# A change to a kernel

A Trainium2 kernel in raw Bass. Each change is traced through the code before it is run; then its result is given, and at the end why.

## The inputs

From the reference program:

~~~python
D_MODEL = 1024
BATCH = 1
SEQ = 1024
DEPTH = 1
N_MEM = 256
D_MIX = D_MODEL
D_RNN = D_MIX // 2
RNN_HEADS = 8
RNN_HEAD_DIM = D_RNN // RNN_HEADS
CONV_WIDTH = 4
LRU_C = 8.0
D_POOL = D_MIX // 4
POOL_WINDOWS = (2, 4, 8, 16)
POOL_GROUPS = len(POOL_WINDOWS)
POOL_GROUP_DIM = D_POOL // POOL_GROUPS
MAX_WINDOW = max(POOL_WINDOWS)
D_XATTN = D_MIX // 4
XATTN_HEADS = 4
XATTN_HEAD_DIM = D_XATTN // XATTN_HEADS
D_IN = 2 * D_RNN + D_POOL + D_XATTN
N_EXPERTS = 32
TOP_K = 4
D_FF = D_MODEL
SWIGLU_ALPHA = 1.702
SWIGLU_LIMIT = 7.0
MOE_BLOCK = 128
RMS_EPS = 1e-6
kernel_name = "hymba_rglru_pool_memxattn_moe"
_drawn_inputs = setup_inputs
def setup_inputs(seed: int = 0) -> dict:
    key = jax.random.key(seed)
    ks = jax.random.split(key, 24)
    f32 = jnp.float32
    L = DEPTH
    def nrm(k, shape, scale):
        return jax.random.normal(k, shape, f32) * scale
    a_c = jax.random.uniform(ks[9], (L, D_RNN), f32, 0.9, 0.999)
    a0 = a_c ** (1.0 / LRU_C)
    lru_lambda = jnp.log(a0) - jnp.log1p(-a0)
    return {
        "x": nrm(ks[0], (BATCH, SEQ, D_MODEL), 1.0),
        "mem": nrm(ks[1], (BATCH, N_MEM, D_MODEL), 1.0),
        "norm_mix_g": 1.0 + nrm(ks[2], (L, D_MODEL), 0.02),
        "w_in": nrm(ks[3], (L, D_MODEL, D_IN), D_MODEL ** -0.5),
        "conv_w": nrm(ks[4], (L, CONV_WIDTH, D_RNN), CONV_WIDTH ** -0.5),
        "conv_b": nrm(ks[5], (L, D_RNN), 0.01),
        "w_rg_a": nrm(ks[6], (L, RNN_HEADS, RNN_HEAD_DIM, RNN_HEAD_DIM), RNN_HEAD_DIM ** -0.5),
        "b_rg_a": nrm(ks[7], (L, D_RNN), 0.01),
        "w_rg_i": nrm(ks[8], (L, RNN_HEADS, RNN_HEAD_DIM, RNN_HEAD_DIM), RNN_HEAD_DIM ** -0.5),
        "b_rg_i": nrm(ks[10], (L, D_RNN), 0.01),
        "lru_lambda": lru_lambda,
        "w_pool": nrm(ks[11], (L, POOL_GROUPS, POOL_GROUP_DIM, POOL_GROUP_DIM), POOL_GROUP_DIM ** -0.5),
        "pool_scale": 1.0 + nrm(ks[12], (L, D_POOL), 0.1),
        "mem_norm_g": 1.0 + nrm(ks[13], (L, D_MODEL), 0.02),
        "w_mem_kv": nrm(ks[14], (L, D_MODEL, 2 * D_XATTN), D_MODEL ** -0.5),
        "w_out": nrm(ks[15], (L, D_MIX, D_MODEL), D_MIX ** -0.5),
        "norm_ffn_g": 1.0 + nrm(ks[16], (L, D_MODEL), 0.02),
        "w_router": nrm(ks[17], (L, D_MODEL, N_EXPERTS), D_MODEL ** -0.5),
        "b_router": nrm(ks[18], (L, N_EXPERTS), 0.01),
        "w_gu": nrm(ks[19], (L, N_EXPERTS, D_MODEL, 2 * D_FF), D_MODEL ** -0.5),
        "b_gu": nrm(ks[20], (L, N_EXPERTS, 2 * D_FF), 0.01),
        "w_down": nrm(ks[21], (L, N_EXPERTS, D_FF, D_MODEL), D_FF ** -0.5),
        "b_down": nrm(ks[22], (L, N_EXPERTS, D_MODEL), 0.01),
        "final_norm_g": 1.0 + nrm(ks[23], (D_MODEL,), 0.02),
    }
def setup_inputs(seed=0):
    import zlib
    import numpy as np
    out = dict(_drawn_inputs(seed))
    spreads = {}
    factors = {'b_rg_a': 52.001,
     'b_rg_i': 31.595,
     'mem_norm_g': 4.605,
     'b_gu': 8.0,
     'b_down': 8.0,
     'final_norm_g': 8.448,
     'b_router': 2.97}
    for name, (base, spread) in spreads.items():
        noise = np.random.default_rng([zlib.crc32(name.encode()), seed]).standard_normal(out[name].shape)
        drawn = base * np.exp(spread * noise) if base else spread * noise
        out[name] = __import__('jax').numpy.asarray(drawn.astype(out[name].dtype))
    for name, factor in factors.items():
        out[name] = (out[name] * factor).astype(out[name].dtype)
    return out
~~~

## The kernel

This version passes the check below. Parts that the changes do not touch are left out, as marked.

~~~python
import math
import concourse.bass as bass
import numpy as np
from concourse import mybir
from contextlib import ExitStack
F32 = mybir.dt.float32
F32R = mybir.dt.float32r
I32 = mybir.dt.int32
U32 = mybir.dt.uint32
ALU = mybir.AluOpType
ACT = mybir.ActivationFunctionType
AX = mybir.AxisListType
P = 128
SEQ, D = 1024, 1024
TT, KT = SEQ // P, D // P
HALF = 512
N_MEM = 256
MT = N_MEM // P
D_RNN, D_POOL, D_XATTN = 512, 256, 256
D_IN = 2 * D_RNN + D_POOL + D_XATTN
RT, PT_ = D_RNN // P, D_POOL // P
CONV = 4
POOL_WINDOWS = (2, 4, 8, 16)
PAD = max(POOL_WINDOWS)
HEADS, HD = 4, 64
E, TOPK = 32, 4
FF = D
EPS = 1e-6
# ... lines 29 to 31 left out
TAIL, TAILS = 32, 2
# ... lines 33 to 38 left out
ROWS = SEQ + DUMP
# ... lines 40 to 43 left out
RING = 6
LAST = 3
BIAS_ROWS = 4
V_CONVW, V_CONVB, V_BA, V_BI, V_LAM, V_PS, V_GMIX, V_GMEM, V_N = 0, 16, 20, 24, 28, 32, 34, 42, 50
# ... lines 48 to 52 left out
def mixer_phase(nc, dram, scratch, shared):
    ctx = ExitStack()
    with ctx:
# ... lines 56 to 60 left out
        def split_in(name, shape, of, byte=0):
            return nc.alloc_sbuf_tensor_at(name, shape, F32R, offset=start[of] + byte)
        def sem(name):
            return ctx.enter_context(nc.semaphore(name))
        raw, utab, ps, ident = shared["raw_all"], shared["utab"], shared["ps"], shared["ident"]
        def bank(i, n=1):
            return ps[:, i:i + n, :]
        rows = sb("rows", [P, 3, D])
        hi_part = sb("hi_part", [P, KT, SEQ], F32R)
        lo_part = split_in("lo_part", [P, KT, SEQ], "raw")
        mixedT = sb("mixedT", [P, KT, SEQ])
# ... lines 72 to 79 left out
        u_pad, r_pad, i_pad = c_tile(0), c_tile(1), c_tile(2)
        uc, a_t, m_t, g_t = c_tile(3), c_tile(4), c_tile(5), c_tile(6)
        x2 = [c_tile(0)[:, 0:D], c_tile(1)[:, 0:D]]
        h2 = [c_tile(2)[:, 0:D], c_tile(3)]
        h2T = [c_tile(4).rearrange("p (k t) -> p k t", k=KT), c_tile(5).rearrange("p (k t) -> p k t", k=KT)]
        g2_row = c_tile(6)
        region_d = sb("region_d", [P, KT * 2 * D_XATTN + KT * N_MEM])
# ... lines 87 to 93 left out
        kT = sb("kT", [P, 2, N_MEM])
        v_sb = sb("v_sb", [P, MT, D_XATTN])
        lower = sb("lower", [P, P])
        ones = sb("ones", [P, P])
        blockdiag = sb("blockdiag", [P, 10, P])
        vrows = sb("vrows", [64, P])
        vec = sb("vec", [P, V_N])
        small = sb("small", [P, 64])
# ... lines 102 to 108 left out
        b_gu_raw = sb("b_gu_raw", [P, 2, HALF])
# ... lines 110 to 120 stand in the diff
        pool_d = m_t
# ... lines 122 to 128 left out
        onehot = sb("onehot", [P, TOPK, E])
        picked = sb("picked", [P, TOPK, E])
# ... lines 131 to 133 left out
        slotf = sb("slotf", [P, TOPK])
# ... lines 135 to 162 stand in the diff
        ucol_done, utab_ready = sem("ucol_done"), sem("utab_ready")
        x_hi_done, w_in_scaled, w_in_hi_done, w_in_lo_done = (sem(n) for n in ("x_hi_done", "w_in_scaled", "w_in_hi_done", "w_in_lo_done"))
        w_out_hi_done, w_out_lo_done, mixed_hi_done, mixed_lo_done = (
# ... lines 166 to 182 stand in the diff
        def w_in_parts(n):
# ... lines 184 to 203 left out
        def _(sp):
            def load_rows(item):
                if item < TT or item >= NORMED:
                    t = item if item < TT else item - NORMED
# ... lines 208 to 214 stand in the diff
                             dram["w_in"][0].rearrange("(k p) n -> p k n", p=P)[:, :, c * P:(c + 1) * P])\
# ... lines 216 to 228 stand in the diff
                sp.dma_start(b_gu_raw[32 * q:32 * q + E, 0, :], b_gu[:, c * HALF:(c + 1) * HALF]).then_inc(b_gu_in, 16)
                sp.dma_start(b_gu_raw[32 * q:32 * q + E, 1, :].rearrange("e (g n) -> e g n", g=2),
                             b_gu.rearrange("e (g q n) -> e g q n", g=2, q=4)[:, :, q, :]).then_inc(b_gu_in, 16)
            for n in range(3, NPROJ):
                sp.wait_ge(w_in_lo_done, n - 2)
                load_w_in(n)
                if n == 5:
                    sp.wait_ge(b_gu_hi_done, 1)
                    sp.wait_ge(b_gu_lo_done, 1)
                    for q in range(4):
                        rows_of = scratch["bias"][:, q].rearrange("e (m s) n -> e m s n", s=2)
                        sp.dma_start(rows_of[:, :, 0, :], b_gu_hi[32 * q:32 * q + E, :, :].bitcast(F32)).then_inc(bias_set, 16)
# ... lines 241 to 247 stand in the diff
            load_w_out(5)
            sp.wait_ge(w_in_lo_done, N_Q + 1)
# ... lines 250 to 255 stand in the diff
            for item in range(NORMED, NORMED + 3):
                load_rows(item)
            for t in range(TT):
                sp.wait_ge(h2_done, t + 1)
                sp.dma_start(scratch["acc"][t * P:(t + 1) * P, :], x2[t % 2]).then_inc(stored[t % 2], 16)
                sp.dma_start(scratch["h2"][t * P:(t + 1) * P, :], h2[t % 2]).then_inc(stored[t % 2], 16)
                if t + 3 < TT:
                    sp.wait_ge(x2_done, t + 1)
# ... lines 264 to 274 left out
        def _(pool):
# ... lines 276 to 297 left out
            pool.iota(iota_p[:, :], [[0, 1]], base=0, channel_multiplier=1,
                      allow_small_or_imprecise_dtypes=True).then_inc(consts, 1)
            pool.iota(tokid[:, :], [[P, TT]], base=0, channel_multiplier=1).then_inc(consts, 1)
            for j in range(PT_):
                pool.iota(inv_w[:, j, :], [[1, PAD]], base=1, channel_multiplier=0,
# ... lines 303 to 310 stand in the diff
                pool.dma_start(blockdiag[0:HD, first:first + n, 0:HD], pairs[0]).then_inc(bd_in, 16)
                pool.dma_start(blockdiag[HD:P, first:first + n, HD:P], pairs[1]).then_inc(bd_in, 16)
            pool.wait_ge(vec_done, 1)
            def scale(n):
                pool.wait_ge(w_in_in[n % 3], ring_value(n, 3))
                nc.gpsimd.tensor_tensor(w_in_sb[:, n % 3, :, :], w_in_sb[:, n % 3, :, :],
                                        vec[:, V_GMIX:V_GMIX + KT].unsqueeze(2).broadcast_to([P, KT, P]), ALU.mult)\
                    .then_inc(w_in_scaled, 1)
# ... lines 319 to 330 left out
            bias = shared["bias_rows"]
# ... lines 332 to 338 left out
            mine = pick_in[:, 1, :].rearrange("p (q s) -> p q s", q=4)
# ... lines 340 to 352 left out
                        in_=entry[:, t, j, :], in_offset=None).then_inc(scattered, 16)
# ... lines 354 to 377 stand in the diff
                    act.wait_ge(b_gu_lo_done, 1)
                    act.wait_ge(bias_set, 16 * 8)
                elif n >= 2:
                    act.wait_ge(proj_ready, 2 * (n - 1))
# ... lines 382 to 422 stand in the diff
                    act.wait_ge(rnn_done, c)
                nc.scalar.activation(r_f, bank(4, 2).rearrange("p b n -> p (b n)"), ACT.Sigmoid,
                                     bias=vec[:, V_BA + c:V_BA + c + 1]).then_inc(sig_done, 1)
                nc.scalar.activation(i_f, bank(6, 2).rearrange("p b n -> p (b n)"), ACT.Sigmoid,
                                     bias=vec[:, V_BI + c:V_BI + c + 1]).then_inc(sig_done, 1)
# ... lines 428 to 430 left out
            def root_of(c):
                act.wait_ge(neg_done, c + 1)
                nc.scalar.activation(r_f, r_f, ACT.Sqrt).then_inc(mult_done, 1)
            def q_evac(j, h):
# ... lines 435 to 450 stand in the diff
                    nc.scalar.activation(mixedT[:, RT + j, h * HALF:(h + 1) * HALF], bank(6 + h)[:, 0, :], ACT.Copy,
                                         scale=vec[:, V_PS + j:V_PS + j + 1]).then_inc(pool_done, 1)
# ... lines 453 to 460 left out
            def exps(t):
                act.wait_ge(nmax_done, t + 1)
                if t >= 2:
                    act.wait_ge(pT_ready, t - 1)
                mx = mx_of[:, t % 2]
# ... lines 466 to 472 stand in the diff
                act.wait_ge(w_out_in[group], 64 if group == 0 else 32)
                if h == 0:
                    act.wait_ge(proj_ready, q_ready(1, 0))
# ... lines 476 to 479 left out
                cols = slice(h * HALF, (h + 1) * HALF)
                nc.scalar.activation(hi_part[:, k, cols], w_out_row[k][:, cols], ACT.Copy).then_inc(w_out_hi_done, 1)
            def mixed_hi_part(t, ks):
# ... lines 483 to 492 left out
                if t >= 2:
                    act.wait_ge(out_ready, t - 1)
                nc.scalar.activation(mixed_hi[t % 2][:, ks, :], mixedT[:, ks, t * P:(t + 1) * P], ACT.Copy).then_inc(mixed_hi_done, 1)
# ... lines 496 to 529 stand in the diff
            pool_out(0)
# ... lines 531 to 554 left out
            def gate_exp(t):
                act.wait_ge(top_done, t + 1)
                nc.scalar.activation(gexp[:, :], top8[:, 0:TOPK], ACT.Exp, bias=small[:, 48:49],
                                     accum_out=small[:, 49:50]).then_inc(gexp_done, 1)
# ... lines 559 to 568 left out
            for t in range(TT):
                shared_attention(t)
                if t:
                    h2T_evac(t - 1)
# ... lines 573 to 581 stand in the diff
        @block.vector
        def _(dve):
            steps = [0]
            def link(ins):
                steps[0] += 1
                ins.then_inc(dve_step, 1)
                dve.wait_ge(dve_step, steps[0])
            V = nc.vector
# ... lines 590 to 616 stand in the diff
                V.tensor_tensor(w_lo, w_in_sb[:, n % 3, :, :], w_hi.bitcast(F32), ALU.subtract).then_inc(w_in_lo_done, 1)
            def scale(n):
                dve.wait_ge(w_in_in[n % 3], ring_value(n, 3))
                V.tensor_tensor(w_in_sb[:, n % 3, :, :], w_in_sb[:, n % 3, :, :],
                                vec[:, V_GMIX:V_GMIX + KT].unsqueeze(2).broadcast_to([P, KT, P]), ALU.mult).then_inc(w_in_scaled, 1)
            def mixed_lo_part(t, i):
# ... lines 623 to 630 left out
                V.tensor_tensor(mixed_lo[t % 2][:, ks, :], mixedT[:, ks, t * P:(t + 1) * P], mixed_hi[t % 2][:, ks, :].bitcast(F32),
                                ALU.subtract).then_inc(mixed_lo_done, 1)
# ... lines 633 to 659 stand in the diff
            link(V.tensor_tensor(s_, z, t_, ALU.mult))
# ... lines 661 to 676 left out
            def conv(c):
                dve.wait_ge(u_done, 2 * c + 2)
                tap = [vec[:, V_CONVW + w * RT + c:V_CONVW + w * RT + c + 1] for w in range(CONV)]
                link(V.tensor_scalar(uc, u_pad[:, PAD:PAD + SEQ], tap[CONV - 1], vec[:, V_CONVB + c:V_CONVB + c + 1],
                                     ALU.mult, ALU.add))
                for w in range(CONV - 1):
                    ins = V.scalar_tensor_tensor(uc, u_pad[:, U0 + w:U0 + w + SEQ], tap[w], uc, ALU.mult, ALU.add)
                    if w < CONV - 2:
# ... lines 685 to 696 stand in the diff
                dve.wait_ge(conv_done, c + 1)
                link(V.tensor_tensor(i_f, i_f, uc, ALU.mult))
                dve.wait_ge(tanh_done, 2 * c + 2)
                link(V.scalar_tensor_tensor(m_t, a_t, 1.0, m_t, ALU.add, ALU.mult))
# ... lines 701 to 707 left out
                link(V.tensor_tensor_scan(m_t, a_t, i_f, 0.0, ALU.mult, ALU.add))
                dve.wait_ge(gelu_done, 2 * c + 2)
                if c == RT - 1:
# ... lines 711 to 720 stand in the diff
                if j:
                    dve.wait_ge(d_done, j)
                src, width = pooled[j], 1
                bufs = [r_pad, i_pad]
                n_all = 1 if j == 0 else 3
                for k in range(n_all):
# ... lines 727 to 729 left out
                    src, width = dst, 2 * width
# ... lines 731 to 742 left out
            def largest(t):
                dve.wait_ge(s_ready, t + 1)
                mx = mx_of[:, t % 2]
                if t >= 2:
# ... lines 747 to 753 stand in the diff
                link(V.reciprocal(mx[:, 3, :], mx[:, 2, :]))
                V.tensor_tensor(prob[:, t % 2], prob[:, t % 2], mx[:, 3, :].unsqueeze(2).broadcast_to([P, HEADS, N_MEM]),
                                ALU.mult).then_inc(prob_done, 1)
            def o_evac(t):
                dve.wait_ge(o_ready, t + 1)
                if t == 0:
                    dve.wait_ge(proj_ready, 2 * NPROJ)
                V.tensor_copy(mixedT[:, RT + PT_:KT, t * P:(t + 1) * P], bank(attention_bank(t))[:, 0, 0:2 * P].rearrange("p (c t) -> p c t", c=2)).then_inc(o_done, 1)
# ... lines 762 to 777 stand in the diff
                V.scalar_tensor_tensor(h2[i], x2[i], rs2[:, i:i + 1], g2_row, ALU.mult, ALU.mult).then_inc(h2_done, 1)
            def pick(t):
                dve.wait_ge(logits_ready, t + 1)
                link(V.tensor_tensor(logits[:, :], bank(6)[:, 0, 0:E], b_r_row[:, :], ALU.add))
# ... lines 782 to 788 left out
            def place(t):
# ... lines 790 to 801 left out
                link(V.tensor_reduce(slotf[:, :], picked[:, :, :], AX.X, ALU.add))
                V.tensor_copy(sloti[:, t, :], slotf[:, :]).then_inc(slot_done, 1)
            def w_out_lo(k, h):
                dve.wait_ge(w_out_hi_done, h * KT + k + 1)
# ... lines 806 to 813 stand in the diff
# ... lines 814 to 875 left out
            link(V.tensor_copy(utab[0:1, :], bank(6)[0:1, 0, :]))
        @block.tensor
        def _(pe):
# ... lines 879 to 891 stand in the diff
                if n == 0:
                    pe.wait_ge(xT_done, 2 * 4 * (h + 1))
# ... lines 894 to 900 stand in the diff
                for k in ks:
                    T.matmul(acc, w_hi[:, k, :], hi_part[:, k, cols], start=(k == 0), stop=False)
                    T.matmul(acc, w_hi[:, k, :], lo_part[:, k, cols], start=False, stop=False)
                    last = T.matmul(acc, w_lo[:, k, :], hi_part[:, k, cols], start=False, stop=(k == KT - 1))
                    if k == KT - 1:
                        last.then_inc(proj_ready, 1)
                    elif n == NPROJ - 1 and h == 1 and k == RT - 1:
                        last.then_inc(x_free, 1)
# ... lines 909 to 924 stand in the diff
                                 memnT[:, k, :], start=(k == 0), stop=(k == KT - 1))
                for m in range(MT):
# ... lines 927 to 930 left out
            def gates(c):
                pe.wait_ge(conv_done, c + 1)
                pe.wait_ge(bd_in, 16 * 6)
                if c:
# ... lines 935 to 941 stand in the diff
                last.then_inc(gates_ready, 1)
# ... lines 943 to 950 stand in the diff
# ... lines 951 to 958 left out
            def scores(t):
# ... lines 960 to 968 left out
                for h in range(HEADS):
                    half = slice((h % 2) * HD, (h % 2 + 1) * HD)
# ... lines 971 to 1098 left out
    at = bass.ds(expert, 1) if not isinstance(expert, int) else slice(expert, expert + 1)
    slot, signal = shared["raw"](p % RING), shared["raw_in"][p % RING]
# ... lines 1101 to 1107 left out
def expert_phase(nc, dram, scratch, shared, out):
    ctx = ExitStack()
    with ctx:
        def sb(name, shape, dt=F32):
            return ctx.enter_context(nc.sbuf_tensor(name, shape, dt))
        def sem(name):
            return ctx.enter_context(nc.semaphore(name))
        utab, ps, raw_in, ident = shared["utab"], shared["ps"], shared["raw_in"], shared["ident"]
# ... lines 1116 to 1131 left out
        bias = sb("bias", [P, HALF], F32R)
# ... lines 1133 to 1150 left out
        square = hid[:, :, :].rearrange("p h n -> p (h n)")
# ... lines 1152 to 1154 left out
        ssq, msq, root, inv, normed, out_done, token_done = (
            sem(n) for n in ("ssq", "msq", "root", "inv", "normed", "out_done", "token_done"))
# ... lines 1157 to 1162 left out
        xT_ready, xT_hi_done, xT_lo_done = (sem(n) for n in ("xT_ready2", "xT_hi_done", "xT_lo_done"))
# ... lines 1164 to 1169 left out
        held = {e: sem(f"held_{e}") for e in ("sp", "pool")}
        block = ctx.enter_context(nc.Block("experts"))
        GATE_UP = (0, 2 * HALF, HALF, 3 * HALF)
# ... lines 1173 to 1303 left out
            def x_hi(item, half):
                act.wait_ge(xT_ready, item + 1)
                S.activation(xT[:, 4 * half:4 * half + 4, 0, :], rows_transposed(1 + 2 * half), ACT.Copy).then_inc(xT_hi_done, 1)
# ... lines 1307 to 1702 left out
def hymba_moe_kernel(nc, dram, out):
    scratch = {
        "h2": nc.dram_tensor("h2_rows", (ROWS, D), F32, kind="Internal").ap(),
        "acc": nc.dram_tensor("acc_rows", (ROWS, D), F32, kind="Internal").ap(),
        "bias": nc.dram_tensor("bias_rows", (E, 4, BIAS_ROWS, HALF), F32, kind="Internal").ap(),
# ... lines 1708 to 1716 left out
            "ident": ctx.enter_context(nc.sbuf_tensor("ident", [P, P], F32)),
# ... lines 1718 to 1743 left out
~~~

## The check

Each version is built for the chip and then run in the instruction-level simulator with its race detector on. The run must end, and the outputs must be finite and agree with the reference within bounds. A version can fail by a data race, a semaphore race, a deadlock, NaN or inf, wrong values, a read of memory that it has not written, or a refusal by the build. The simulator fills memory that was never written with NaN and refuses most reads of bytes that still belong to an earlier tile.

## Change 1, to the kernel above

~~~diff
--- before.py
+++ after.py
@@ -110,11 +110,10 @@
         b_gu_hi = sb("b_gu_hi", [P, 2, HALF], F32R)
         mixed_lo.append(split_in("mixed_lo1", [P, KT, P], "b_gu_hi"))
         b_gu_lo = sb("b_gu_lo", [P, 2, HALF], F32R)
-        scales = nc.alloc_sbuf_tensor_at("scales", [P, 2, P], F32, offset=start["b_gu_lo"])
         w_out_h = nc.alloc_sbuf_tensor_at("w_out_h", [P, D], F32, offset=start["b_gu_hi"])
         q_split = [split_in("q_split0", [P, KT, P], "b_gu_raw"), split_in("q_split1", [P, KT, P], "b_gu_lo")]
         r_f, i_f = r_pad[:, 0:SEQ], i_pad[:, 0:SEQ]
-        w_out_row = [rows[:, 0, :], rows[:, 1, :], rows[:, 2, :], w_out_h[:, :],
+        w_out_row = [rows[:, 0, :], rows[:, 1, :], w_out_h[:, :], rows[:, 2, :],
                      w_in_sb[:, 1, :, :].rearrange("p k n -> p (k n)"), a_t, u_pad[:, 0:D], r_pad[:, 0:D]]
         v_pad = region_c[:, 3 * (PAD + SEQ):4 * (PAD + SEQ)]
         pooled = [u_pad, v_pad]
@@ -135,28 +134,33 @@
         sloti = sb("sloti", [P, TT, TOPK], I32)
         entry = sb("entry", [P, TT, TOPK, 2], I32)
         gexp = sb("gexp", [P, TOPK])
+        mem_scale = [b[:, :, :].rearrange("p j e -> p (j e)") for b in (onehot, picked)]
+        rs_row = rows[:, 2, :]
+        rs_diag, mem_diag = m_t.rearrange("p (s t) -> p s t", s=TT), uc[:, 0:MT * P].rearrange("p (s t) -> p s t", s=MT)
         cnt = sb("cnt", [P, 8, E])
         ucol = sb("ucol", [P, 12])
         mx_of = sb("mx", [P, 2, 4, HEADS])
         ss, ms, sd, rs = (small[:, i * 10:(i + 1) * 10] for i in range(4))
         ss2, ms2, sd2, rs2 = (small[:, 40 + i * 2:42 + i * 2] for i in range(4))
-        rows_in = [sem(f"rows_in{i}") for i in range(7)]
+        q_scale = small[:, 51:51 + TT]
+        rows_in = [sem(f"rows_in{i}") for i in range(9)]
         w_in_in = [sem(f"w_in_in{i}") for i in range(3)]
         vrows_in, bd_in, kv_in, wout_in, router_in = (sem(n) for n in ("vrows_in", "bd_in", "kv_in", "wout_in", "router_in"))
         w_out_in = [wout_in] + [sem(f"w_out_in{i}") for i in range(1, 3)]
         x_free = sem("x_free")
         gain_in = sem("gain_in_ffn")
-        consts, bd_zero, zero_out, table_set = (sem(n) for n in ("consts", "bd_zero", "zero_out", "table_set"))
+        consts, zero_out, table_set = (sem(n) for n in ("consts", "zero_out", "table_set"))
         vecT_ready, vec_done, lam_abs, lam_exp, lam_done = (sem(n) for n in ("vecT_ready", "vec_done", "lam_abs", "lam_exp", "lam_done"))
-        ss_done, ms_done, sd_done, xn_done, xT_ready, xT_done = (sem(n) for n in ("ss_done", "ms_done", "sd_done", "xn_done", "xT_ready", "xT_done"))
+        ss_done, ms_done, sd_done, diag_done, xT_ready, xT_done = (sem(n) for n in ("ss_done", "ms_done", "sd_done", "diag_done", "xT_ready", "xT_done"))
+        rs_row_ready, rs_row_done, g_scaled = sem("rs_row_ready"), sem("rs_row_done"), sem("g_scaled")
         proj_ready, kv_ready, kv_done = (sem(n) for n in ("proj_ready", "kv_ready", "kv_done"))
         u_done, pu_done, conv_done, gates_ready, sig_done, tanh_done, neg_done, mult_done, gelu_done, rnn_done = (
             sem(n) for n in ("u_done", "pu_done", "conv_done", "gates_ready", "sig_done", "tanh_done", "neg_done", "mult_done", "gelu_done", "rnn_done"))
         pads_zero, d_done, pool_ready, pool_done, q_done = (sem(n) for n in ("pads_zero", "d_done", "pool_ready", "pool_done", "q_done"))
         s_ready, nmax_done, exp_done, prob_done, pT_ready, pT_done, o_ready, o_done = (
             sem(n) for n in ("s_ready", "nmax_done", "exp_done", "prob_done", "pT_ready", "pT_done", "o_ready", "o_done"))
-        out_ready, x2_done, ss2_done, ms2_done, sd2_done, h2_done, h2T_ready, h2T_done = (
-            sem(n) for n in ("out_ready", "x2_done", "ss2_done", "ms2_done", "sd2_done", "h2_done", "h2T_ready", "h2T_done"))
+        out_ready, x2_done, h2_done, h2T_ready, h2T_done = (
+            sem(n) for n in ("out_ready", "x2_done", "h2_done", "h2T_ready", "h2T_done"))
         stored = [sem("stored0"), sem("stored1")]
         logits_ready, top_done, gexp_done, mask_done, rank_ready, slot_done, scattered = (
             sem(n) for n in ("logits_ready", "top_done", "gexp_done", "mask_done", "rank_ready", "slot_done", "scattered"))
@@ -166,17 +170,20 @@
             sem(n) for n in ("w_out_hi_done", "w_out_lo_done", "mixed_hi_done", "mixed_lo_done"))
         b_gu_in, b_gu_hi_done, b_gu_lo_done, bias_set, const_set, pick_done = (
             sem(n) for n in ("b_gu_in", "b_gu_hi_done", "b_gu_lo_done", "bias_set", "const_set", "pick_done"))
-        rs_done = sem("rs_done")
         dve_step, pool_step = sem("dve_step"), sem("pool_step")
         NORMED = TT + MT
-        row_slots = [rows[:, i, :] for i in range(3)] + [region_d[:, i * D:(i + 1) * D] for i in range(4)]
+        row_slots = [rows[:, i, :] for i in range(3)] + [region_d[:, i * D:(i + 1) * D] for i in range(4)]\
+            + [mixedT[:, i, :] for i in range(3)]
         def row_slot(item):
-            n = len(row_slots)
+            return item if item < NORMED else (item - NORMED) % 3
+        def row_in(item):
+            if item < TT:
+                return rows_in[item], 16
             if item < NORMED:
-                return item % n, item // n + 1
-            return (item - NORMED) % 3, sum(i % n == (item - NORMED) % 3 for i in range(NORMED)) + (item - NORMED) // 3 + 1
+                return rows_in[TT], 16 * MT
+            return rows_in[row_slot(item)], 16 * (2 + (item - NORMED) // 3)
         def row_tile(item):
-            return row_slots[row_slot(item)[0]]
+            return row_slots[row_slot(item)]
         NPROJ = D_IN // P
         PROJ = [c for r in range(RT) for c in (r, RT + r)] + [2 * RT, 2 * RT + 1, 2 * RT + 2, 2 * RT + 3]
         N_POOL, N_Q = 2 * RT, 2 * RT + 2
@@ -208,7 +215,7 @@
                     src = dram["x"][0, t * P:(t + 1) * P, :]
                 else:
                     src = dram["mem"][0, (item - TT) * P:(item - TT + 1) * P, :]
-                sp.dma_start(row_tile(item), src).then_inc(rows_in[row_slot(item)[0]], 16)
+                sp.dma_start(row_tile(item), src).then_inc(row_in(item)[0], 16)
             def load_w_in(n):
                 c = PROJ[n]
                 sp.dma_start(w_in_sb[:, n % 3, :, :],
@@ -216,13 +223,17 @@
                     .then_inc(w_in_in[n % 3], 16)
             def load_w_out(k):
                 sp.dma_start(w_out_row[k], dram["w_out"][0, k * P:(k + 1) * P, :]).then_inc(w_out_in[w_out_group(k)], 16)
-            for item in range(len(row_slots)):
+            for item in range(TT // 2):
                 load_rows(item)
-            for n in range(3):
-                load_w_in(n)
-                sp.wait_ge(xT_ready, n + 1)
-                load_rows(len(row_slots) + n)
-            sp.wait_ge(xT_ready, len(row_slots))
+            load_w_in(0)
+            for item in range(TT // 2, TT):
+                load_rows(item)
+            load_w_in(1)
+            for item in range(TT, NORMED):
+                load_rows(item)
+            load_w_in(2)
+            sp.wait_ge(xT_ready, 7)
+            sp.wait_ge(ss_done, 7)
             sp.dma_start(w_kv_sb, dram["w_mem_kv"][0].rearrange("(k p) n -> p k n", p=P)).then_inc(kv_in, 16)
             b_gu = dram["b_gu"][0]
             for q, c in enumerate((0, 2, 1, 3)):
@@ -241,7 +252,7 @@
                         sp.dma_start(rows_of[:, :, 1, :], b_gu_lo[32 * q:32 * q + E, :, :].bitcast(F32)).then_inc(bias_set, 16)
                 if n == 8:
                     sp.wait_ge(bias_set, 16 * 8)
-                    for k in range(RT):
+                    for k in range(RT - 1):
                         load_w_out(k)
             sp.wait_ge(rnn_done, RT)
             sp.dma_start(g2_row, dram["norm_ffn_g"][0:1, :].broadcast_to([P, D])).then_inc(gain_in, 16)
@@ -250,6 +261,8 @@
             load_w_out(4)
             sp.wait_ge(d_done, 1)
             load_w_out(6)
+            sp.wait_ge(pu_done, 2 * PT_)
+            load_w_out(3)
             sp.wait_ge(d_done, 2)
             load_w_out(7)
             sp.wait_ge(w_out_lo_done, KT + 3)
@@ -303,8 +316,8 @@
                           allow_small_or_imprecise_dtypes=True).then_inc(consts, 1)
             pool.iota(run[:, :], [[CAP, E]], base=0, channel_multiplier=0,
                       allow_small_or_imprecise_dtypes=True).then_inc(consts, 1)
-            pool.memset(blockdiag[:, :, :], 0.0).then_inc(bd_zero, 1)
-            pool.wait_ge(bd_zero, 1)
+            pool.memset(blockdiag[:, :, :], 0.0).then_inc(pool_step, 1)
+            pool.wait_ge(pool_step, 4)
             maps = [(0, RT, dram["w_rg_a"][0]), (RT, RT, dram["w_rg_i"][0]), (2 * RT, PT_, dram["w_pool"][0])]
             for first, n, w in maps:
                 pairs = w.rearrange("(c two) i j -> two i c j", two=2)
@@ -354,24 +367,22 @@
         @block.scalar
         def _(act):
             def square(s):
-                act.wait_ge(rows_in[row_slot(s)[0]], 16 * row_slot(s)[1])
+                act.wait_ge(row_in(s)[0], row_in(s)[1])
                 if s:
                     act.wait_ge(ss_done, s)
                 nc.scalar.activation(g_t, row_tile(s), ACT.Square, accum_out=ss[:, s:s + 1])\
                     .then_inc(ss_done, 1)
-            def root(s):
-                act.wait_ge(ms_done, s + 1)
-                nc.scalar.activation(sd[:, s:s + 1], ms[:, s:s + 1], ACT.Sqrt).then_inc(sd_done, 1)
             def x_hi(s):
                 act.wait_ge(xT_ready, s + 1)
-                nc.scalar.activation(hi_part[:, 0:4, s * P:(s + 1) * P],
-                                     bank(4 + 2 * (s % 2))[:, 0, :].rearrange("p (k t) -> p k t", k=4),
-                                     ACT.Copy).then_inc(x_hi_done, 1)
-            def row_scale(s):
-                if s >= 2:
-                    act.wait_ge(xT_ready, s - 1)
-                act.wait_ge(rs_done, s + 1)
-                nc.scalar.activation(scales[:, s % 2, :], ident[:, :], ACT.Copy, scale=rs[:, s:s + 1]).then_inc(xn_done, 1)
+                for b in range(2):
+                    nc.scalar.activation(hi_part[:, 4 * b:4 * b + 4, s * P:(s + 1) * P],
+                                         bank(4 + 2 * (s % 2) + b)[:, 0, :].rearrange("p (k t) -> p k t", k=4),
+                                         ACT.Copy).then_inc(x_hi_done, 1)
+            def row_scales():
+                act.wait_ge(rs_row_ready, 1)
+                nc.scalar.activation(rs_row, bank(6, 2).rearrange("p b n -> p (b n)"), ACT.Copy).then_inc(rs_row_done, 1)
+                for m in range(MT):
+                    nc.scalar.activation(mem_scale[m], bank(5)[:, 0, m * P:(m + 1) * P], ACT.Copy).then_inc(rs_row_done, 1)
             def w_in_hi(n):
                 act.wait_ge(w_in_scaled, n + 1)
                 if n == N_Q:
@@ -382,41 +393,23 @@
                 nc.scalar.activation(w_in_parts(n)[0], w_in_sb[:, n % 3, :, :], ACT.Copy).then_inc(w_in_hi_done, 1)
             act.preload_act_table(ACT.Sqrt)
             square(0)
-            square(1)
-            act.wait_ge(consts, 1)
-            root(0)
-            for s in range(NORMED):
-                if s + 2 < NORMED:
-                    square(s + 2)
-                if s + 1 < NORMED:
-                    root(s + 1)
-                row_scale(s)
-                if 1 <= s <= TT:
-                    x_hi(s - 1)
-                if s == 5 or s == 7:
-                    w_in_hi((s - 5) // 2)
+            for s in range(TT):
+                x_hi(s)
+                if s == 4:
+                    w_in_hi(0)
+            w_in_hi(1)
+            for s in range(1, NORMED):
+                square(s)
+            act.wait_ge(ms_done, 1)
+            nc.scalar.activation(sd[:, 0:NORMED], ms[:, 0:NORMED], ACT.Sqrt).then_inc(sd_done, 1)
             act.wait_ge(lam_abs, 1)
             nc.scalar.activation(lam[:, 1, :], lam[:, 0, :], ACT.Exp, scale=-1.0).then_inc(lam_exp, 1)
-            act.wait_ge(pads_zero, 2)
-            act.wait_ge(zero_out, 32)
-            act.wait_ge(table_set, 16)
-            act.wait_ge(vec_done, 1)
-            act.wait_ge(lam_done, 2)
-            def u_evac(c):
-                if c:
-                    act.wait_ge(conv_done, c)
+            row_scales()
+            def gate_of(c):
                 for h in range(2):
-                    act.wait_ge(proj_ready, 4 * c + h + 1)
-                    nc.scalar.activation(u_pad[:, PAD + h * HALF:PAD + (h + 1) * HALF], bank(2 * ((2 * c) % 2) + h)[:, 0, :],
-                                         ACT.Copy).then_inc(u_done, 1)
-            def g_evac(c):
-                if c:
-                    act.wait_ge(rnn_done, c)
-                act.wait_ge(ss_done, NORMED)
-                for h in range(2):
-                    act.wait_ge(proj_ready, 4 * c + 2 + h + 1)
-                    nc.scalar.activation(g_t[:, h * HALF:(h + 1) * HALF], bank(2 + h)[:, 0, :],
-                                         ACT.Gelu_apprx_tanh).then_inc(gelu_done, 1)
+                    act.wait_ge(g_scaled, 2 * c + h + 1)
+                    half = g_t[:, h * HALF:(h + 1) * HALF]
+                    nc.scalar.activation(half, half, ACT.Gelu_apprx_tanh).then_inc(gelu_done, 1)
             def gate_values(c):
                 act.wait_ge(gates_ready, c + 1)
                 if c:
@@ -435,16 +428,6 @@
                 act.wait_ge(proj_ready, q_ready(j, h))
                 nc.scalar.activation(qT[:, j, h * HALF:(h + 1) * HALF], bank(2 * j + h)[:, 0, :],
                                      ACT.Copy).then_inc(q_done, 1)
-            def pooled_evac(j, h):
-                n = N_POOL + j
-                if h == 0:
-                    if j:
-                        act.wait_ge(rnn_done, RT)
-                    else:
-                        act.wait_ge(conv_done, RT)
-                act.wait_ge(proj_ready, 2 * n + h + 1)
-                nc.scalar.activation(pooled[j][:, PAD + h * HALF:PAD + (h + 1) * HALF], bank(2 * (n % 2) + h)[:, 0, :],
-                                     ACT.Copy).then_inc(pu_done, 1)
             def pool_out(j):
                 for h in range(2):
                     act.wait_ge(pool_ready, 2 * j + h + 1)
@@ -466,7 +449,7 @@
                 for h in range(HEADS):
                     at = 2 * (h % 2) + h // 2
                     nc.scalar.activation(prob[:, t % 2, h, :], ps[:, attention_bank(t) + h % 2, (h // 2) * N_MEM:(h // 2 + 1) * N_MEM],
-                                         ACT.Exp, bias=mx[:, 1, at:at + 1], scale=HD ** -0.5,
+                                         ACT.Exp, bias=mx[:, 1, at:at + 1], scale=q_scale[:, t:t + 1],
                                          accum_out=mx[:, 2, h:h + 1]).then_inc(exp_done, 1)
             def w_out_hi(k, h):
                 group = w_out_group(k)
@@ -496,34 +479,32 @@
             def mixed_hi_tile(t):
                 for ks in k_parts(t):
                     mixed_hi_part(t, ks)
-            u_evac(0)
             w_in_hi(2)
             act.wait_ge(b_gu_in, 16 * 8)
             nc.scalar.activation(b_gu_hi[:, :, :], b_gu_raw[:, :, :], ACT.Copy).then_inc(b_gu_hi_done, 1)
             act.wait_ge(const_set, 12)
             nc.scalar.activation(shared["pick"][:, :, :], pick_in[:, :, :], ACT.Copy).then_inc(pick_done, 1)
-            g_evac(0)
+            gate_of(0)
             w_in_hi(3)
             act.wait_ge(kv_ready, 1)
-            nc.scalar.activation(kT[:, :, :], bank(4)[:, 0, :].rearrange("p (c m) -> p c m", c=2), ACT.Copy)\
-                .then_inc(kv_done, 1)
-            nc.scalar.activation(v_sb[:, :, :], bank(5)[:, 0, :].rearrange("p (c m) -> p c m", c=MT), ACT.Copy)\
-                .then_inc(kv_done, 1)
+            for m in range(MT):
+                nc.scalar.activation(v_sb[:, m, :], bank(5)[:, 0, m * D_XATTN:(m + 1) * D_XATTN], ACT.Copy,
+                                     scale=rs[:, TT + m:TT + m + 1]).then_inc(kv_done, 1)
+            act.wait_ge(pads_zero, 2)
+            act.wait_ge(zero_out, 32)
+            act.wait_ge(table_set, 16)
+            act.wait_ge(vec_done, 1)
+            act.wait_ge(lam_done, 2)
             gate_values(0)
             for c in range(1, RT):
                 root_of(c - 1)
-                u_evac(c)
                 w_in_hi(2 * c + 2)
-                g_evac(c)
+                gate_of(c)
                 w_in_hi(2 * c + 3)
                 gate_values(c)
-            pooled_evac(0, 0)
             root_of(RT - 1)
-            pooled_evac(0, 1)
             w_in_hi(N_Q)
             act.preload_act_table(ACT.Exp)
-            pooled_evac(1, 0)
-            pooled_evac(1, 1)
             w_in_hi(N_Q + 1)
             mixed_hi_part(0, K_PARTS[0])
             q_evac(0, 0)
@@ -573,9 +554,9 @@
                 act.wait_ge(x2_done, t + 1)
                 if t >= 2:
                     act.wait_ge(stored[t % 2], 32 * (t // 2))
-                nc.scalar.activation(h2[t % 2], x2[t % 2], ACT.Square, accum_out=ss2[:, t % 2:t % 2 + 1]).then_inc(ss2_done, 1)
-                act.wait_ge(ms2_done, t + 1)
-                nc.scalar.activation(sd2[:, t % 2:t % 2 + 1], ms2[:, t % 2:t % 2 + 1], ACT.Sqrt).then_inc(sd2_done, 1)
+                nc.scalar.activation(h2[t % 2], x2[t % 2], ACT.Square, accum_out=ss2[:, t % 2:t % 2 + 1]).then_inc(ss_done, 1)
+                act.wait_ge(ms_done, t + 2)
+                nc.scalar.activation(sd2[:, t % 2:t % 2 + 1], ms2[:, t % 2:t % 2 + 1], ACT.Sqrt).then_inc(sd_done, 1)
             gate_exp(TT - 2)
             h2T_evac(TT - 1)
             gate_exp(TT - 1)
@@ -590,27 +571,56 @@
             def vector_columns():
                 dve.wait_ge(vecT_ready, 1)
                 V.tensor_copy(vec[:, :], bank(0)[:, 0, 0:V_N]).then_inc(vec_done, 1)
-            def row_scale(s):
-                dve.wait_ge(sd_done, s + 1)
-                V.reciprocal(rs[:, s:s + 1], sd[:, s:s + 1]).then_inc(rs_done, 1)
-            def mean_square(s):
-                dve.wait_ge(ss_done, s + 1)
-                V.tensor_scalar(ms[:, s:s + 1], ss[:, s:s + 1], 1.0 / D, EPS, ALU.mult, ALU.add).then_inc(ms_done, 1)
+            def row_roots():
+                dve.wait_ge(ss_done, NORMED)
+                V.tensor_scalar(ms[:, 0:NORMED], ss[:, 0:NORMED], 1.0 / D, EPS, ALU.mult, ALU.add).then_inc(ms_done, 1)
+                dve.wait_ge(sd_done, 1)
+                link(V.reciprocal(rs[:, 0:NORMED], sd[:, 0:NORMED]))
+                V.tensor_tensor(rs_diag, ident[:, :].unsqueeze(1).broadcast_to([P, TT, P]),
+                                rs[:, 0:TT].unsqueeze(2).broadcast_to([P, TT, P]), ALU.mult).then_inc(diag_done, 1)
+                V.tensor_tensor(mem_diag, ident[:, :].unsqueeze(1).broadcast_to([P, MT, P]),
+                                rs[:, TT:NORMED].unsqueeze(2).broadcast_to([P, MT, P]), ALU.mult).then_inc(diag_done, 1)
+                link(V.tensor_scalar(q_scale, rs[:, 0:TT], HD ** -0.5, None, ALU.mult))
             def xT_evac(s):
-                dve.wait_ge(xT_ready, s + 1)
                 for b in range(2):
                     src = bank(4 + 2 * (s % 2) + b)[:, 0, :].rearrange("p (k t) -> p k t", k=4)
                     if s < TT:
                         at = (slice(None), slice(4 * b, 4 * b + 4), slice(s * P, (s + 1) * P))
-                        if b:
-                            link(V.tensor_copy(hi_part[at], src))
-                        else:
-                            dve.wait_ge(x_hi_done, s + 1)
+                        dve.wait_ge(x_hi_done, 2 * s + b + 1)
                         V.tensor_tensor(lo_part[at], src, hi_part[at].bitcast(F32), ALU.subtract).then_inc(xT_done, 1)
                     else:
+                        dve.wait_ge(xT_ready, s + 1)
                         V.tensor_tensor(memnT[:, 4 * b:4 * b + 4, (s - TT) * P:(s - TT + 1) * P], src,
                                         vec[:, V_GMEM + 4 * b:V_GMEM + 4 * b + 4].unsqueeze(2).broadcast_to([P, 4, P]),
                                         ALU.mult).then_inc(xT_done, 1)
+            def scaled(out, n, h, signal):
+                dve.wait_ge(proj_ready, 2 * n + h + 1)
+                cols = slice(h * HALF, (h + 1) * HALF)
+                V.tensor_tensor(out[:, cols], bank(2 * (n % 2) + h)[:, 0, :], rs_row[:, cols], ALU.mult).then_inc(signal, 1)
+            def u_evac(c):
+                if c:
+                    dve.wait_ge(conv_done, c)
+                for h in range(2):
+                    scaled(u_pad[:, PAD:PAD + SEQ], 2 * c, h, u_done)
+            def g_evac(c):
+                if c:
+                    dve.wait_ge(rnn_done, c)
+                for h in range(2):
+                    scaled(g_t, 2 * c + 1, h, g_scaled)
+            def pooled_evac(j):
+                if j:
+                    dve.wait_ge(rnn_done, RT)
+                else:
+                    dve.wait_ge(conv_done, RT)
+                for h in range(2):
+                    scaled(pooled[j][:, PAD:PAD + SEQ], N_POOL + j, h, pu_done)
+            def keys_evac():
+                dve.wait_ge(kv_ready, 1)
+                dve.wait_ge(rs_row_done, 1 + MT)
+                for m in range(MT):
+                    mine = slice(m * P, (m + 1) * P)
+                    V.tensor_tensor(kT[:, :, mine], bank(4)[:, 0, :].rearrange("p (c m) -> p c m", c=2)[:, :, mine],
+                                    mem_scale[m].unsqueeze(1).broadcast_to([P, 2, P]), ALU.mult).then_inc(kv_done, 1)
             def w_in_lo(n):
                 dve.wait_ge(w_in_hi_done, n + 1)
                 w_hi, w_lo = w_in_parts(n)
@@ -633,27 +643,22 @@
             def mixed_lo_tile(t):
                 for i in range(len(k_parts(t))):
                     mixed_lo_part(t, i)
-            mean_square(0)
-            mean_square(1)
-            row_scale(0)
-            for s in range(NORMED):
-                if s + 1 < NORMED:
-                    row_scale(s + 1)
-                if s + 2 < NORMED:
-                    mean_square(s + 2)
-                if s == 3:
+            for s in range(TT):
+                xT_evac(s)
+                if s == 1:
                     vector_columns()
                     dve.wait_ge(vec_done, 1)
-                if s:
-                    xT_evac(s - 1)
-                if s == 6 or s == 8:
-                    w_in_lo((s - 6) // 2)
+                if s == 4:
+                    w_in_lo(0)
+            w_in_lo(1)
             scale(2)
-            xT_evac(NORMED - 1)
-            scale(3)
+            for s in range(TT, NORMED):
+                xT_evac(s)
             y, z, s_, s2_, p_, t_ = (lam[:, i, :] for i in (2, 1, 3, 4, 5, 6))
             link(V.tensor_scalar(y, vec[:, V_LAM:V_LAM + RT], -1.0, None, ALU.mult))
             V.tensor_tensor(lam[:, 0, :], y, vec[:, V_LAM:V_LAM + RT], ALU.max).then_inc(lam_abs, 1)
+            row_roots()
+            scale(3)
             dve.wait_ge(lam_exp, 1)
             link(V.tensor_scalar(t_, z, 2.0, None, ALU.add))
             link(V.reciprocal(t_, t_))
@@ -685,12 +690,17 @@
                         link(ins)
                     else:
                         ins.then_inc(conv_done, 1)
+            dve.wait_ge(rs_row_done, 1)
+            dve.wait_ge(pads_zero, 2)
+            u_evac(0)
             conv(0)
+            g_evac(0)
             dve.wait_ge(b_gu_hi_done, 1)
             V.tensor_tensor(b_gu_lo[:, :, :], b_gu_raw[:, :, :], b_gu_hi[:, :, :].bitcast(F32), ALU.subtract)\
                 .then_inc(b_gu_lo_done, 1)
             w_in_lo(2)
             scale(4)
+            keys_evac()
             for c in range(RT):
                 w_in_lo(2 * c + 3)
                 dve.wait_ge(sig_done, 2 * c + 2)
@@ -711,10 +721,12 @@
                     link(V.memset(v_pad[:, 0:PAD], 0.0))
                 V.tensor_tensor(mixedT[:, c, :], m_t, g_t, ALU.mult).then_inc(rnn_done, 1)
                 if c + 1 < RT:
+                    u_evac(c + 1)
                     conv(c + 1)
                 w_in_lo(2 * c + 4)
                 if c + 1 < RT:
                     scale(2 * c + 6)
+                    g_evac(c + 1)
             W = PAD + SEQ
             def pool_windows(j):
                 dve.wait_ge(pu_done, 2 * j + 2)
@@ -747,7 +759,7 @@
                     dve.wait_ge(prob_done, t - 1)
                 link(V.tensor_reduce(mx[:, 0, :], bank(attention_bank(t), 2).rearrange("p b (h m) -> p (b h) m", h=2),
                                      AX.X, ALU.max))
-                V.tensor_scalar(mx[:, 1, :], mx[:, 0, :], -(HD ** -0.5), None, ALU.mult).then_inc(nmax_done, 1)
+                V.tensor_scalar(mx[:, 1, :], mx[:, 0, :], q_scale[:, t:t + 1], -1.0, ALU.mult, ALU.mult).then_inc(nmax_done, 1)
             def divide(t):
                 mx = mx_of[:, t % 2]
                 dve.wait_ge(exp_done, HEADS * (t + 1))
@@ -762,16 +774,16 @@
             def residual(t):
                 dve.wait_ge(out_ready, t + 1)
                 item = NORMED + t
-                dve.wait_ge(rows_in[row_slot(item)[0]], 16 * row_slot(item)[1])
+                dve.wait_ge(row_in(item)[0], row_in(item)[1])
                 if t >= 2:
                     dve.wait_ge(stored[t % 2], 32 * (t // 2))
                 V.tensor_tensor(x2[t % 2], bank(out_bank(t), 2).rearrange("p b n -> p (b n)"), row_tile(item),
                                 ALU.add).then_inc(x2_done, 1)
             def norm(t):
                 i = t % 2
-                dve.wait_ge(ss2_done, t + 1)
-                V.tensor_scalar(ms2[:, i:i + 1], ss2[:, i:i + 1], 1.0 / D, EPS, ALU.mult, ALU.add).then_inc(ms2_done, 1)
-                dve.wait_ge(sd2_done, t + 1)
+                dve.wait_ge(ss_done, NORMED + t + 1)
+                V.tensor_scalar(ms2[:, i:i + 1], ss2[:, i:i + 1], 1.0 / D, EPS, ALU.mult, ALU.add).then_inc(ms_done, 1)
+                dve.wait_ge(sd_done, t + 2)
                 link(V.reciprocal(rs2[:, i:i + 1], sd2[:, i:i + 1]))
                 if t >= 2:
                     dve.wait_ge(h2T_ready, t - 1)
@@ -806,8 +818,10 @@
                 cols = slice(h * HALF, (h + 1) * HALF)
                 V.tensor_tensor(lo_part[:, k, cols], w_out_row[k][:, cols], hi_part[:, k, cols].bitcast(F32), ALU.subtract)\
                     .then_inc(w_out_lo_done, 1)
+            pooled_evac(0)
             pool_windows(0)
             w_in_lo(N_Q + 1)
+            pooled_evac(1)
             pool_windows(1)
             mixed_lo_part(0, 0)
             for k in range(RT):
@@ -879,13 +893,20 @@
             T = nc.tensor
             pe.wait_ge(consts, 1)
             def transpose_rows(s):
-                pe.wait_ge(xn_done, s + 1)
+                pe.wait_ge(row_in(s)[0], row_in(s)[1])
                 if s >= 2:
                     pe.wait_ge(xT_done, 2 * (s - 1))
                 for k in range(KT):
-                    last = T.matmul(bank(4 + 2 * (s % 2) + k // 4)[:, 0, (k % 4) * P:(k % 4 + 1) * P],
-                                    row_tile(s)[:, k * P:(k + 1) * P], scales[:, s % 2, :], start=True, stop=True)
+                    last = T.transpose(bank(4 + 2 * (s % 2) + k // 4)[:, 0, (k % 4) * P:(k % 4 + 1) * P],
+                                       row_tile(s)[:, k * P:(k + 1) * P], ident[:, :])
                 last.then_inc(xT_ready, 1)
+            def row_scales():
+                pe.wait_ge(diag_done, 2)
+                pe.wait_ge(xT_done, 2 * NORMED)
+                pe.wait_ge(consts, 8)
+                for h in range(2):
+                    T.matmul(bank(6 + h)[:, 0, :], ones[:, :], m_t[:, h * HALF:(h + 1) * HALF], start=True, stop=True)
+                T.matmul(bank(5)[:, 0, 0:MT * P], ones[:, :], uc[:, 0:MT * P], start=True, stop=True).then_inc(rs_row_ready, 1)
             def project_half(n, h, ks=range(KT)):
                 pe.wait_ge(w_in_lo_done, n + 1)
                 w_hi, w_lo = w_in_parts(n)
@@ -894,7 +915,7 @@
                     pe.wait_ge(vec_done, 1)
                 if 2 <= n < N_Q:
                     c = (n - 2) // 2
-                    pe.wait_ge(u_done if n % 2 == 0 else gelu_done, 2 * c + h + 1)
+                    pe.wait_ge(u_done if n % 2 == 0 else g_scaled, 2 * c + h + 1)
                 elif n >= N_Q:
                     pe.wait_ge(pu_done, 2 * (n - N_Q) + h + 1)
                 acc, cols = bank(2 * (n % 2) + h)[:, 0, :], slice(h * HALF, (h + 1) * HALF)
@@ -909,16 +930,23 @@
             def project(n):
                 for h in range(2):
                     project_half(n, h)
-            for s in range(NORMED):
-                if s == 2:
+            for s in range(TT):
+                if s == 1:
                     pe.wait_ge(vrows_in, 16 * 8)
                     T.transpose(bank(0)[:, 0, 0:V_N], vrows[0:V_N, :], ident[0:V_N, 0:V_N]).then_inc(vecT_ready, 1)
                 transpose_rows(s)
-                if s >= TT - 1 and s < NORMED - 1:
-                    project_half(0, s - TT + 1)
+                if s >= TT // 2:
+                    k = 2 * (s - TT // 2)
+                    project_half(0, 0, range(k, k + 2))
+            project_half(0, 1)
+            transpose_rows(TT)
+            project_half(1, 0)
+            transpose_rows(TT + 1)
+            project_half(1, 1)
+            row_scales()
             def keys_values():
                 pe.wait_ge(kv_in, 16)
-                pe.wait_ge(xT_done, 2 * NORMED)
+                pe.wait_ge(rs_row_done, 1 + MT)
                 for c in range(2):
                     for k in range(KT):
                         T.matmul(bank(4)[:, 0, c * N_MEM:(c + 1) * N_MEM], w_kv_sb[:, k, c * P:(c + 1) * P],
@@ -935,7 +963,7 @@
                     pe.wait_ge(sig_done, 2 * c)
                 for g in ((1, 0) if c == 0 else (0, 1)):
                     if c == 0 and g == 0:
-                        pe.wait_ge(kv_done, 2)
+                        pe.wait_ge(kv_done, 2 * MT)
                     for h in range(2):
                         last = T.matmul(bank(4 + 2 * g + h)[:, 0, :], blockdiag[:, g * RT + c, :],
                                         uc[:, h * HALF:(h + 1) * HALF], start=True, stop=True)
@@ -943,8 +971,8 @@
             for c in range(RT):
                 if c:
                     project(2 * c)
-                project(2 * c + 1)
-                if c == 0:
+                    project(2 * c + 1)
+                else:
                     keys_values()
                 gates(c)
             def pool_map(j):
~~~

### Trace

1. The diff in order.
   - Layout: `scales` goes; `w_out_row[2]` and `[3]` swap, so k=2 is `w_out_h` and k=3 is `rows[:, 2, :]`. `mem_scale` is laid over `onehot`/`picked`, `rs_row` over `rows[:, 2, :]`, `rs_diag` over `m_t`, `mem_diag` over `uc`, `q_scale` over `small[:, 51:59]`.
   - Semaphores: nine `rows_in`; `ss_done`, `ms_done`, `sd_done` absorb the second norm's counts; `rs_row_ready`, `rs_row_done`, `g_scaled` are new.
   - Row slots: ten, the last three in `mixedT`.
   - SP: load order; `load_w_out` takes k=0..2 at n==8 and k=3 after `pu_done` 4.
   - Pool: `bd_zero` becomes `pool_step` 4.
   - ACT: unscaled split of x in two halves, squares later, one root, `row_scales`, gelu in place, v scaled by rs.
   - DVE: `row_roots`, scaled evacuations, keys, `q_scale` in the softmax.
   - PE: plain transposes, `row_scales` into banks 5 to 7, half 0 of projection 0 interleaved.

2. Row semaphores. Items 0..7 each wait for 16 on their own semaphore. Items 8 and 9 share `rows_in[8]` and wait for 32, so both have landed. Residual item 10 waits for 16*(2+0)=32 on `rows_in[0]`, which holds 16 from item 0; item 13 waits for 48. The counts agree.

3. Can `w_kv` overwrite rows not yet read? Items 3..6 sit in `region_d`. SP waits `xT_ready` 7 and `ss_done` 7, covering transposes and squares of items 0..6. Closed by those two waits.

4. Transposes and PSUM. Tile s uses banks 4+2(s%2) and the next. ACT raises `x_hi_done` per half; DVE waits 2s+b+1. For s=0, b=0 DVE reads bank 4 while ACT reads bank 5: different banks. PE's tile 2 waits `xT_done` 2, tile 9 waits 16. Each DVE subtraction follows ACT's read of its bank, so `xT_done` covers both readers.

5. Projection 0, half 0 is cut into four pairs of k after tiles 4..7. Its first piece needs `xT_done` 8 and `w_in_lo_done` 1. DVE issues `w_in_lo(0)` after `xT_evac(4)`; tile 4 was transposed before the piece. ACT's `w_in_hi(0)` follows `x_hi(4)`. No cycle. `start` is true only at k=0, and the interleaved transposes use other banks, so the accumulation in bank 0 stands.

6. Row scales. DVE waits `ss_done` 10, writes `ms`, raises `ms_done` 1; ACT's root raises `sd_done` 1; DVE writes the diagonals. PE waits `diag_done` 2 and `xT_done` 20, then writes banks 6, 7, 5. ones × diag gives each token's scale in every partition. ACT writes `rs_row` after `rs_row_ready`; slot 2's earlier readers are the transpose and `square(2)`, both done, the latter seen through `ss_done` 10. `uc` is rewritten by `conv(0)` only after `rs_row_done` 1, which follows the PE reads. `consts` 8 and `pool_step` 4 depend on left-out increments.

7. Keys and values. PE waits `rs_row_done` 3 before writing banks 4 and 5. `kv_done` gets two from ACT and two from DVE; gates wait for 4. Bank 4 is read by DVE, bank 5 by ACT. Closed.

8. Loop over c. For c=0: `u_evac(0)`, `conv(0)`, `g_evac(0)`, then `w_in_lo(2)`. Projection 2 waits `u_done` 1 and 2 before reusing banks 0 and 1; projection 3 waits `g_scaled` 1 and 2. For c=3 the waits are `u_done` 7, 8 and `g_scaled` 7, 8. `g_evac(1)` follows `rnn_done` 1. ACT's `gate_of(c)` needs `g_scaled`, whose producer does not wait for that gelu. Is there a cycle through `w_in_lo(2c+4)`? ACT issues `w_in_hi(4)` after `root_of(0)` and before `gate_of(1)`, so no.

9. Second norm. `ss_done` 10+t+1, `ms_done` t+2, `sd_done` t+2 match one initial increment of the latter two and ten of the first.

10. Late load of k=3. `rs_row` shares `rows[:, 2, :]` and is last read in `pooled_evac(1)`, whose second half brings `pu_done` to 4. SP waits `pu_done` 2*PT_ = 4 before `load_w_out(3)`. The load cannot overtake a reader of the scales. ACT's group 0 wait for 64 assumes four loads; the grouping function is left out, but k=0..3 fits that constant.

11. How does the swap affect the end of those buffers? `rows` is refilled with residual rows by
    `sp.wait_ge(w_out_lo_done, KT + 3)`, then `for item in range(NORMED, NORMED + 3): load_rows(item)`.
    Items 10, 11, 12 go to `row_slot` 0, 1, 2, that is `rows[:, 0..2, :]`. The wait, unchanged, is for 11.

12. What does 11 cover? `w_out_lo(k, h)` waits `w_out_hi_done` h*KT+k+1, so the high parts are counted with h outer and k inner. In that order, increment 11 = 8+3 is k=2 of h=1. Before the change, k=0, 1, 2 were the three slots of `rows`, and 11 released exactly those. Now k=2 is `w_out_h`, and `rows[:, 2, :]` is k=3, whose h=1 low part is increment 12.

13. Does another line hold the load of item 12? Between the wait and the loads there is none. SP's earlier waits, `d_done` 2 and `pu_done` 4, precede the split. The DMA may therefore write `rows[:, 2, 512:1024]` while DVE still does `V.tensor_tensor(lo_part[:, k, cols], w_out_row[k][:, cols], ...)` for k=3, h=1. The ACT read of the same half is likewise not implied by 11, since `w_out_lo_done` 11 only implies `w_out_hi_done` 11. Loads of items 10 and 11 do not wait for DVE either. The Trainium skill's DMA page says the ordering an author has is the completion semaphore and a wait by the issuing queue; here that wait is one short.

14. Could the left-out calls of `w_out_lo` issue k=3, h=1 earlier? The h*KT+k+1 threshold and the old KT+3 both fit k in ascending order; the loop's visible start `for k in range(RT)` agrees. The weight-buffer `w_out_h` (k=2) shares bytes with `mixed_lo1`, but its last read is now even earlier in the order.

15. Weighing. The counts, banks and scale rows close. The stale `KT + 3` leaves the DMA of item 12 unordered with the k=3, h=1 reads of `rows[:, 2, :]`. A race detector would meet it whatever the timing, before the resulting values are compared. The forecast is a data race, with the left-out call order the remaining uncertainty.

Verdict before the run: it fails with a data race (chance of passing: 8 in 100).

### Result

The version failed with a data race.

~~~text
RaceCondition: Single-core race (core 0)
WRITE(rows) without proper synchronization with prior op READ(rows) which is Activation instruction #107, but this WRITE is only synchronized with Activation instructions through #106. The current op is SDMA packets on HWDGE queue of SP (qSPDynamicHW) engines 0,1,2,3,4,5,6,7,8,9,10,11,12,13,14,15 (#50 on engine 0).
Prior Instruction I-574 : ACT Activation wait:S[x_free]>=1 out=[dt.float32r@hi_part_set+3584:[[8192, 128], [1, 512]]] in=[dt.float32@rows_set+2560:[[3072, 128], [1, 512]], 0, 1, 0] func=ActivationFunctionType.Copy  update:S[w_out_hi_done]++1
Current Instruction I-131 :  SP DMACopy out=[dt.float32@rows_set+2048:[[3072, 128], [1, 1024]]] in=[dt.float32@in_x_set+262144:[[1024, 128], [1, 1024]]] queue=qSPDynamicHW mode=Copy oob_is_err=True cce_op=AluOpType.bypass single_packet=False ant_dge_precooked=True  update:S[rows_in2]+=16
~~~

## Trying a fix

Steps 11 to 13 found it. I-131 is item 12's load into rows_set+2048; I-574, Activation #107, reads rows_set+2560, the second half of k=3, while the wait covers #106. A repair can supply split count KT + 4, which covers ACT's and DVE's reads alike.

~~~diff
--- before.py
+++ after.py
@@ -266,5 +266,5 @@
             sp.wait_ge(d_done, 2)
             load_w_out(7)
-            sp.wait_ge(w_out_lo_done, KT + 3)
+            sp.wait_ge(w_out_lo_done, KT + 4)
             for item in range(NORMED, NORMED + 3):
                 load_rows(item)
~~~

Count 12 is k=3, h=1, and its low part waits for the matching high part, so both readers of rows[:, 2, :] finish before the three loads. All eight w_out loads are issued before the wait, so the later count should add no cycle. rows_in thresholds 32 and 48 stay. The remaining risk is a second fault that the race hid, likely in the left-out order of the splits or in the reuse of w_out_h. Chance of passing: 87 in 100.

The patched version passed the check.

The run confirms that waiting for count 12 removes the reported race and shows no second fault; the patched version was not run on a chip. The patch cures the fault. Items 10 and 11, whose slots count 11 already released, now wait one split longer, because one wait guards all three loads. The change itself is kept whole.

## Why change 1 failed

The deciding rule is in the code: a wait on a semaphore releases a buffer only if the buffer's last reads are ordered before the increments that the wait counts, or are otherwise ordered before the refill. Before the change slot 2 held k=2, whose last split is the eleventh, so the same wait covered all three slots of `rows`.

On a chip the DMA is equally unordered with ACT, and the Trainium skill's DMA page leaves ordering to semaphore waits by the issuing queue. Row bytes of x could replace w_out; whether they would in practice is not run.

The trace in hindsight. The forecast was right, and by the reported cause: steps 11 to 13 decided it, placing the stale count one short and naming the ACT read as well as the DVE one.

Step 13 has one false sentence: "Loads of items 10 and 11 do not wait for DVE either." All three loads follow `sp.wait_ge(w_out_lo_done, KT + 3)`, a wait on DVE's 11th increment, which covers slots 0 and 1.

The call order of `w_out_lo` (step 14) rested on left-out lines; the message's unsynchronized read of k=3, h=1 and the pass with count 12 bear it out. Step 6 (`consts` 8, `pool_step` 4) and step 10's grouping also rested on left-out lines; the patched version, differing in the one wait, passed with them.

To carry over. When a change permutes which index lives in which buffer, recount every wait whose threshold stood for the old last reader of that buffer, especially one guarding a DMA refill on another queue.
